# A change to a kernel

A Trainium2 kernel in raw Bass. Each change is traced through the code before it is run; then its result is given, and at the end why.

## The inputs

From the reference program:

~~~python
D_MODEL = 1024
BATCH = 1
SEQ = 256
DEPTH = 2
CHUNK = 64
D_MIX = D_MODEL
D_LRU = D_MIX // 2
LRU_BLOCKS = 8
LRU_BLOCK = D_LRU // LRU_BLOCKS
CONV_WIDTH = 4
LRU_C = 8.0
D_ATTN = D_MIX - D_LRU
HEAD_DIM = 64
N_Q_HEADS = D_ATTN // HEAD_DIM
N_KV_HEADS = 2
Q_PER_KV = N_Q_HEADS // N_KV_HEADS
D_KV = N_KV_HEADS * HEAD_DIM
WINDOW = 128
WINDOW_CHUNKS = WINDOW // CHUNK
BAND = WINDOW_CHUNKS * CHUNK
ROT_DIM = HEAD_DIM // 4
ROPE_THETA = 500000.0
MASK_VALUE = -1e30
OFF_GATE = D_LRU
OFF_Q = 2 * D_LRU
OFF_K = OFF_Q + D_ATTN
OFF_V = OFF_K + D_KV
D_IN = OFF_V + D_KV
D_FF = 2816
N_EXPERTS = 8
TOP_K = 2
D_FF_EXPERT = 2816
MOE_BLOCK = 256
N_DENSE = (DEPTH + 1) // 2
N_MOE = DEPTH // 2
DEEPNORM_ALPHA = (2 * DEPTH) ** 0.25
DEEPNORM_BETA = (8 * DEPTH) ** -0.25
LN_EPS = 1e-5
kernel_name = 'hybrid_rglru_swa_moe_deepnorm'
F32 = jnp.float32
~~~

The reference program's inputs, by name, type and shape:

~~~text
x: float32 [1, 256, 1024]
ln1_g: float32 [2, 1024]
ln1_b: float32 [2, 1024]
w_in: float32 [2, 1024, 1792]
conv_w: float32 [2, 4, 512]
conv_b: float32 [2, 512]
lru_wa: float32 [2, 8, 64, 64]
lru_ba: float32 [2, 512]
lru_wx: float32 [2, 8, 64, 64]
lru_bx: float32 [2, 512]
lru_lambda: float32 [2, 512]
attn_sink: float32 [2, 8]
w_out: float32 [2, 1024, 1024]
ln2_g: float32 [2, 1024]
ln2_b: float32 [2, 1024]
ffn_w_gate: float32 [1, 1024, 2816]
ffn_w_up: float32 [1, 1024, 2816]
ffn_w_down: float32 [1, 2816, 1024]
router_w: float32 [1, 1024, 8]
router_b: float32 [1, 8]
exp_w_gate: float32 [1, 8, 1024, 2816]
exp_w_up: float32 [1, 8, 1024, 2816]
exp_w_down: float32 [1, 8, 2816, 1024]
~~~

## The kernel

This version passes the check below. Parts that the changes do not touch are left out, as marked.

~~~python
from contextlib import ExitStack
import numpy as np
import concourse.bass as bass
from concourse import mybir
F32 = mybir.dt.float32
F32R = mybir.dt.float32r
I32 = mybir.dt.int32
U32 = mybir.dt.uint32
ALU = mybir.AluOpType
ACT = mybir.ActivationFunctionType
AX = mybir.AxisListType.X
P = 128
T = 256
NT = T // P
D = 1024
KT = D // P
DEPTH = 2
DLRU = 512
CT = DLRU // P
TAPS = 4
HD = 64
NH = 8
NKV = 2
CH = 64
ROT = 16
F = 2816
FC = 256
NCH = F // FC
NE = 8
ALPHA = float((2 * DEPTH) ** 0.25)
EPS = 1e-5
BIG = 1.0e6
PW = 2048
RING = 11
SPLIT = 3
HW = PW // 2
MIXP = 11
FFP = 3 * NCH
STREAM = 2 * MIXP + FFP
NPIECE = STREAM + NE * FFP
FFORDER = [("A", 0), ("B", 0)]
# ... lines 42 to 44 left out
STEP = {kc: i for i, kc in enumerate(FFORDER)}
H_AT = {STEP[("B", c)] + 1: c for c in range(NCH)}
T_AFTER = {(STEP[("A", 1)] if c == 0 else STEP[("D", c - 1)]): c for c in range(NCH - 1)}
HT_AT = {i + 1: c for i, c in T_AFTER.items()}
T_MID = STEP[("D", NCH - 2)]
SCAT_AFTER = {3: 0, 9: 1}
ACC_AT = {4: (0, 0), 7: (0, 1), 10: (1, 0), 13: (1, 1)}
ST_AFTER = 10
ST_AT = 11
S_AT = 14
GATHER_AFTER = {17: 0, 20: 1}
XG_AT = FFP - 1
WARM = {"start": 8, "mixer": 2, "dense": 12, "last_mixer": 18, "tile": 20, "split": 9, "rank": 10, "slots": 5}
POOL_PIECES = (MIXP + 1, MIXP + FFP + 1)
CHANW = TAPS * CT + 4 * CT
PARW = CHANW + 2 * NH
class Steps:
    def __init__(self, eng, sem):
        self.eng, self.sem, self.base, self.k = eng, sem, 0, 0
    def link(self, ins):
        self.mark(ins)
        self.settle()
    def mark(self, ins):
        self.k += 1
        ins.then_inc(self.sem, 1)
    def settle(self):
        self.eng.wait_ge(self.sem, self.base + self.k)
def build(nc, W, x_d, par_d, wbd_d, gb_d, cst_d, rt_d, out_d):
    with ExitStack() as ctx:
        def sb(name, shape, dt=F32):
            return ctx.enter_context(nc.sbuf_tensor(name, shape, dt))
        def sem(name):
            return ctx.enter_context(nc.semaphore(name))
        raw = sb("raw", [P, RING, PW])
# ... lines 79 to 82 left out
        al = sb("al", [P, KT * T], F32R)
        hth = sb("hth", [P, NT, FC], F32R)
        htl = sb("htl", [P, NT, FC], F32R)
        ident = sb("ident", [P, P])
        par = sb("par", [P, DEPTH, PARW])
        cs = sb("cs", [P, NT, 2, ROT])
        nsp = sb("nsp", [P, 5, DEPTH, CT])
        sm = sb("sm", [P, 4, 16])
        bnst = sb("bnst", [P, NT, 2, 6])
        mv = sb("mv", [P, NT, 2])
        rstd = sb("rstd", [P, NT])
        njob_i = sb("njob_i", [P, 1], I32)
        junk = sb("junk", [P, 9])
        with nc.sbuf_tensor("scr", [P, 10384], F32) as scr:
            pass
        rtab = sb("rtab", [P, 3 * P + KT * NE + NE])
        msc = sb("msc", [P, 224])
        S = sb("S", [P, NT, P], F32R)
        ST = sb("ST", [P, NT, P], F32R)
        xnh = sb("xnh", [P, NT, D], F32R)
        xnl = sb("xnl", [P, NT, D], F32R)
        he = sb("he", [P, FC])
        yh = sb("yh", [P, D], F32R)
        acc = sb("acc", [P, NT, D])
        yl = sb("yl", [P, D], F32R)
        xTh = ah[:, :].rearrange("p (k t) -> p k t", k=KT)
        xTl = al[:, :].rearrange("p (k t) -> p k t", k=KT)
        xgh = ah[:, 0:KT * P].rearrange("p (k s) -> p k s", k=KT)
        xgl = al[:, 0:KT * P].rearrange("p (k s) -> p k s", k=KT)
        def region(first, n, pat=None, **kw):
            r = scr[:, first:first + n]
            return r.rearrange(pat, **kw) if pat else r
        wbd = region(0, 1024, pat="p (g c n) -> p g c n", g=2, c=CT)
        avec = region(0, 1024, pat="p (c t) -> p c t", c=CT)
# ... lines 117 to 125 left out
        gb = region(6160, 2048, pat="p (a n) -> p a n", a=2)
# ... lines 127 to 139 left out
        def small(first, n, pat=None, **kw):
            r = msc[:, first:first + n]
            return r.rearrange(pat, **kw) if pat else r
# ... lines 143 to 148 left out
        mk = small(96, 16, "p (t e) -> p t e", t=NT)
        tw = small(112, 8, "p (a t) -> p a t", a=4)
        wt = small(120, 2 * 18, "p (t e) -> p t e", t=NT)
        ps_ = small(156, 2 * 18, "p (t e) -> p t e", t=NT)
        wc = small(192, 2)
        pc = small(194, 2)
        cm = small(196, 2)
        far = small(200, 16, "p (t e) -> p t e", t=NT)
        hbuf = ((hth[:, :, :], htl[:, :, :]),
                tuple(a[:, 0:NT * FC].rearrange("p (t n) -> p t n", t=NT) for a in (yh, yl)))
        ysc = raw[:, RING - 1, D:2 * D]
        y32 = raw[:, RING - 1, 0:D]
        gbx = x[:, :, :]
        bank = ctx.enter_context(nc.psum_tensor("bank", [P, 8, 512], F32))
        raw_in = [sem(f"raw_in{s}") for s in range(RING)]
        first_in = sem("first_in")
        hi_rdy = sem("hi_rdy")
        lo_rdy = sem("lo_rdy")
        pool_lo = sem("pool_lo")
        used = sem("piece_used")
        x_in = [sem(f"x_in{t}") for t in range(NT)]
        ident_in = sem("ident_in")
        cs_in = sem("cs_in")
        par_in = sem("par_in")
        wbd_in = sem("wbd_in")
        gb_in = sem("gb_in")
        rt_in = sem("rt_in")
        warm_rdy = sem("warm_rdy")
        x_rdy = sem("x_rdy")
        xT_ps = sem("xT_ps")
        xTh_rdy = sem("xTh_rdy")
# ... lines 180 to 193 left out
        sq_rdy = sem("sq_rdy")
        ylru_rdy = sem("ylru_rdy")
        yh_rdy = sem("yh_rdy")
        yl_rdy = sem("yl_rdy")
        s_ps = sem("s_ps")
        s_max = sem("s_max")
        s_exp = sem("s_exp")
        es_rdy = sem("es_rdy")
        y0_ps = sem("y0_ps")
        rw_h = sem("rw_h")
        rw_l = sem("rw_l")
        yh_sb = sem("yh_sb")
        xn_h = sem("xn_h")
        xn_l = sem("xn_l")
        acc0_rdy = sem("acc0_rdy")
        p_rdy = sem("p_rdy")
        pt_ps = sem("pt_ps")
        pt_sb = sem("pt_sb")
        o_ps = sem("o_ps")
        acc_done = sem("acc_done")
        wc_rdy = sem("wc_rdy")
        ysc_rdy = sem("ysc_rdy")
        acc1_rdy = sem("acc1_rdy")
        rs_rdy = sem("rs_rdy")
        xc_rdy = sem("xc_rdy")
        xs_rdy = sem("xs_rdy")
# ... lines 220 to 226 left out
        hTh_rdy = sem("hTh_rdy")
        hTl_rdy = sem("hTl_rdy")
# ... lines 229 to 245 left out
        dve_step = sem("dve_step")
        dve_tail = sem("dve_tail")
        yh_last = sem("yh_last")
        out_done = sem("out_done")
        block = ctx.enter_context(nc.Block())
        SB = (0, 1, 7, 6)
        LB = (7, 1, 0, 6)
        def xbank(t, g):
            return 6 * t + g
        @block.sync
        def _(sp):
            sp.dma_start(x[:, 0, :], x_d[0]).then_inc(x_in[0], 16)
            sp.dma_start(ident[:], cst_d[:, 0:P]).then_inc(ident_in, 16)
            sp.dma_start(raw[:, 0, 0:HW], W[0][:, 0:HW]).then_inc(first_in, 16)
            sp.dma_start(x[:, 1, :], x_d[1]).then_inc(x_in[1], 16)
            sp.dma_start(raw[:, 0, HW:PW], W[0][:, HW:PW]).then_inc(raw_in[0], 16)
            for s in range(1, RING):
                sp.dma_start(raw[:, s, :], W[s]).then_inc(raw_in[s], 16)
            rounds = NPIECE // RING
            with sp.Fori(1, rounds) as r:
                for s in range(RING):
                    sp.wait_ge(lo_rdy, r * (2 * RING) + 2 * (s + 1 - RING))
                    sp.dma_start(raw[:, s, :], W[bass.ds(r * RING + s, 1)].rearrange("a p n -> (a p) n")
                                 ).then_inc(raw_in[s], 16)
            sp.wait_ge(tab_rdy, 1)
            njob = sp.value_load(njob_i[0:1, 0:1], min_val=NE, max_val=2 * NE)
            with sp.If(njob > NE):
                with sp.Fori(rounds, njob * (FFP // RING) + STREAM // RING) as r:
                    for s in range(RING):
                        sp.wait_ge(lo_rdy, r * (2 * RING) + 2 * (s + 1 - RING))
                        sp.dma_start(raw[:, s, :],
                                     W[bass.ds(r * RING + (s - NE * FFP), 1)].rearrange("a p n -> (a p) n")
                                     ).then_inc(raw_in[s], 16)
            for s in range(2):
                sp.wait_ge(lo_rdy, njob * (2 * FFP) + 2 * (STREAM + s + 1 - RING))
                sp.dma_start(raw[:, s, 0:16], W[STREAM + s][:, 0:16]).then_inc(raw_in[s], 16)
            for t in range(NT):
                for n in range(2):
                    if t == 0:
                        sp.wait_ge(xb_rdy, n + 1)
                    else:
                        sp.wait_ge(x_rdy, 2 * (2 * DEPTH - 1) * NT + n + 1)
                    sp.dma_start(out_d[t][:, n * 512:(n + 1) * 512],
                                 acc[:, t, n * 512:(n + 1) * 512]).then_inc(out_done, 16)
            sp.wait_ge(out_done, 16 * 2 * NT)
        @block.gpsimd
        def _(pool):
            pool.dma_start(par[:], par_d).then_inc(par_in, 16)
            pool.dma_start(cs[:], cst_d[:, P:P + 64].rearrange("p (t a n) -> p t a n", t=NT, a=2)).then_inc(cs_in, 16)
            def low(p):
                for h in range(2):
                    pool.wait_ge(hi_rdy, 2 * p + h + 1)
                    nc.gpsimd.tensor_tensor(wlo[:, p % SPLIT, h * HW:(h + 1) * HW], raw[:, p % RING, h * HW:(h + 1) * HW],
                                            whi[:, p % SPLIT, h * HW:(h + 1) * HW].bitcast(F32),
                                            ALU.subtract).then_inc(pool_lo, 1)
            for l in range(DEPTH):
                if l:
                    pool.wait_ge(x_rdy, 4 * l * NT)
                pool.dma_start(scr[:, 0:1024], wbd_d[l]).then_inc(wbd_in, 16)
                if l == DEPTH - 1:
                    pool.wait_ge(ylru_rdy, 2 * DEPTH)
                    pool.dma_start(rtab[:], rt_d).then_inc(rt_in, 16)
                pool.wait_ge(pt_ps, 4 * (l + 1))
                pool.dma_start(gb.rearrange("p a n -> p (a n)"), gb_d[2 * l]).then_inc(gb_in, 16)
                if l == 0:
                    low(POOL_PIECES[0])
                pool.wait_ge(x_rdy, 2 * NT * (2 * l + 1))
                if l == 0:
                    pool.dma_start(gb.rearrange("p a n -> p (a n)"), gb_d[1]).then_inc(gb_in, 16)
                    low(POOL_PIECES[1])
                else:
                    pool.wait_ge(acc0_rdy, NT)
                    pool.dma_start(gbx.rearrange("p a n -> p (a n)"), gb_d[3]).then_inc(gb_in, 16)
                    pool.wait_ge(gb_in, 16 * 4)
                    for n in range(2):
                        pool.wait_ge(acc_done, 1)
                        pool.wait_ge(ysc_rdy, n + 1)
                        sl = acc[:, 1, n * 512:(n + 1) * 512]
                        nc.gpsimd.tensor_tensor(sl, sl, ysc[:, n * 512:(n + 1) * 512], ALU.add).then_inc(acc1_rdy, 1)
                    for n in range(2):
                        pool.wait_ge(xs_rdy, n + 1)
                        sl = acc[:, 0, n * 512:(n + 1) * 512]
                        nc.gpsimd.tensor_tensor(sl, sl, gbx[:, 1, n * 512:(n + 1) * 512], ALU.add).then_inc(xb_rdy, 1)
        @block.tensor
        def _(pe):
            def piece(p, h=1):
                if p in POOL_PIECES:
                    pe.wait_ge(pool_lo, 2 * POOL_PIECES.index(p) + h + 1)
                else:
                    pe.wait_ge(lo_rdy, 2 * p + h + 1)
            def transpose_x(ph, t):
                for g in range(2):
                    if ph == 0:
                        pe.wait_ge(x_in[t], 16)
                        pe.wait_ge(ident_in, 16)
                    else:
                        pe.wait_ge(x_rdy, 2 * (NT * (ph - 1) + t) + g + 1)
                    for k in range(4):
                        last = nc.tensor.transpose(bank[:, xbank(t, g), k * P:(k + 1) * P],
                                                   x[:, t, (4 * g + k) * P:(4 * g + k + 1) * P], ident[:])
                    last.then_inc(xT_ps, 1)
            def keep_warm(n, b, src=ah[:, 4 * T:4 * T + 512]):
                for _ in range(n):
                    nc.tensor.matmul(bank[:, b, :], src[:, 0:P], src, start=True, stop=True)
            def split_ready(ph, t, g):
                pe.wait_ge(xTl_rdy, 4 * ph + 2 * t + g + 1)
            def three(out, sh, sl, mh, ml, first, last):
                nc.tensor.matmul(out, sh, mh, start=first, stop=False, skip_group_check=True)
                nc.tensor.matmul(out, sh, ml, start=False, stop=False, skip_group_check=True)
                return nc.tensor.matmul(out, sl, mh, start=False, stop=last, skip_group_check=True)
            def mixer(l):
                p0 = l * (MIXP + FFP)
                def wslot(p):
                    s = p % SPLIT
                    return (whi[:, s, :].rearrange("p (k n) -> p k n", k=KT),
                            wlo[:, s, :].rearrange("p (k n) -> p k n", k=KT))
                def channels(p, b):
                    piece(p)
                    wh, wl = wslot(p)
                    for c in range(2):
                        for k in range(KT):
                            last = three(bank[:, b, c * T:(c + 1) * T], wh[:, k, c * P:(c + 1) * P],
                                         wl[:, k, c * P:(c + 1) * P], xTh[:, k, :], xTl[:, k, :], k == 0, k == KT - 1)
                            if c and k % 4 == 3:
                                last.then_inc(used, 1)
                def rows(p, b, t, first=False):
                    wh, wl = wslot(p)
                    for k in range(KT):
                        if k % 4 == 0:
                            if first:
                                split_ready(2 * l, t, k // 4)
                            piece(p, k // 4)
                        last = three(bank[:, b, t * 256:(t + 1) * 256], xTh[:, k, t * P:(t + 1) * P],
                                     xTl[:, k, t * P:(t + 1) * P], wh[:, k, :], wl[:, k, :], k == 0, k == KT - 1)
                        if t == NT - 1 and k % 4 == 3:
                            last.then_inc(used, 1)
                def gates(cp):
                    pe.wait_ge(wbd_in, 16 * (l + 1))
                    pe.wait_ge(uc_rdy, CT * l + 2 * cp + 2)
                    for g in range(2):
                        b = cp if g == 0 else 7 - cp
                        for c in range(2):
                            last = nc.tensor.matmul(bank[:, b, c * T:(c + 1) * T], wbd[:, g, 2 * cp + c, :],
                                                    uc[:, 2 * cp + c, :], start=True, stop=True)
                        last.then_inc(gate_ps, 1)
# ... lines 391 to 404 left out
                def heads(j):
                    return lambda t, k: (xTh[:, 2 * j + k, t * P:(t + 1) * P], xTl[:, 2 * j + k, t * P:(t + 1) * P])
# ... lines 407 to 474 left out
            def down(p, act_t, first, last_piece, t):
                for k in range(2):
                    piece(p, k)
                    last = downmm(p % SPLIT, k, act_t(t, k), first and k == 0, last_piece and k == 1, t)
                    if t == NT - 1:
                        last.then_inc(used, 1)
                if last_piece and t == 0:
                    last.then_inc(y0_ps, 1)
# ... lines 483 to 496 left out
            def gate_up(slot, half, k, th, tl, t, b):
                wh = whi[:, slot, k * 512:(k + 1) * 512]
                wl = wlo[:, slot, k * 512:(k + 1) * 512]
                kk = 4 * half + k
                return three(bank[:, b, :], th[:, kk, t * P:(t + 1) * P], tl[:, kk, t * P:(t + 1) * P],
                             wh, wl, kk == 0, kk == KT - 1)
            def transpose_h(src, nt):
                for t in range(nt):
                    for k in range(2):
                        last = nc.tensor.transpose(bank[:, 6 + t, k * P:(k + 1) * P], src(t, k), ident[:])
                last.then_inc(hT_ps, 1)
            def dense():
                def gate_up_tile(i, half, t):
                    for k in range(4):
                        if k % 2 == 0:
                            piece(MIXP + i, k // 2)
                        last = gate_up((MIXP + i) % SPLIT, half, k, xTh, xTl, t, t)
                        if i == 1 and t == 0:
                            if k == 1:
                                transpose_x(1, 1)
                            if k == 3:
                                last.then_inc(gu0_ps, 1)
                        if t == NT - 1 and k % 2:
                            last.then_inc(used, 1)
                def turn_h(c):
                    pe.wait_ge(h_rdy, NT * (c + 1))
                    if c:
                        pe.wait_ge(hTl_rdy, c)
                    transpose_h(lambda t, k: hs[:, t, k * P:(k + 1) * P], NT)
# ... lines 526 to 532 left out
                for i, (kind, c) in enumerate(FFORDER):
                    if i < 2:
                        continue
                    for t in range(NT):
                        if kind == "D":
# ... lines 538 to 540 left out
                            down(MIXP + i, lambda t, k: (hh[:, t, k * P:(k + 1) * P], hl[:, t, k * P:(k + 1) * P]),
                                 c == 0, c == NCH - 1, t)
                        else:
                            if kind == "A":
                                pe.wait_ge(h_rdy, NT * (c - 1) + t + 1)
                            gate_up_tile(i, "AB".index(kind), t)
                        if i == T_MID and t == 0:
                            turn_h(NCH - 1)
                    if i in T_AFTER:
                        turn_h(T_AFTER[i])
            def gather(b):
                for k in range(4):
                    kk = 4 * b + k
                    for n, (t, a) in enumerate(((0, xnh), (0, xnl), (1, xnh), (1, xnl))):
                        last = nc.tensor.matmul(bank[:, 4 + b, k * P:(k + 1) * P], a[:, t, kk * P:(kk + 1) * P],
                                                S[:, t, :], start=(n == 0), stop=(n == 3))
                last.then_inc(xg_ps, 1)
            def scatter(t, n, b):
                nc.tensor.matmul(bank[:, b, :], ST[:, t, :], yh[:, n * 512:(n + 1) * 512], start=True, stop=False)
                nc.tensor.matmul(bank[:, b, :], ST[:, t, :], yl[:, n * 512:(n + 1) * 512], start=False,
                                 stop=True).then_inc(sc_ps, 1)
            def router():
                keep_warm(WARM["last_mixer"], 6)
                transpose_x(3, 0)
                keep_warm(WARM["tile"], 6, htl[:, :, :].rearrange("p t n -> p (t n)"))
                transpose_x(3, 1)
                keep_warm(WARM["split"], 3, htl[:, :, :].rearrange("p t n -> p (t n)"))
                split_ready(3, 1, 1)
                pe.wait_ge(rw_l, 1)
                for k in range(KT):
                    nc.tensor.matmul(bank[0:2 * NE, 2, 0:T], rw2[:, k].rearrange("p a e -> p (a e)"), xTh[:, k, :],
                                     start=k == 0, stop=False, skip_group_check=True)
                    last = nc.tensor.matmul(bank[0:NE, 2, 0:T], rw2[:, k, 0, :], xTl[:, k, :], start=False,
                                            stop=k == KT - 1, skip_group_check=True)
                last.then_inc(lgT_ps, 1)
                pe.wait_ge(lgT_sb, 1)
                for t in range(NT):
                    nc.tensor.transpose(bank[:, 3, 3 * NE + 2 * t * NE:3 * NE + 2 * (t + 1) * NE],
                                        lgs[0:2 * NE, t * P:(t + 1) * P], ident[0:2 * NE, 0:2 * NE]).then_inc(lg_ps, 1)
                keep_warm(WARM["rank"], 4)
                pe.wait_ge(mk_rdy, 1)
                nc.tensor.matmul(bank[:, 3, 0:NE], tri, mk[:, 0, :], start=True, stop=True)
                nc.tensor.matmul(bank[:, 3, NE:2 * NE], ones, mk[:, 0, :], start=True, stop=False)
                nc.tensor.matmul(bank[:, 3, NE:2 * NE], tri, mk[:, 1, :], start=False, stop=True)
                nc.tensor.matmul(bank[:, 3, 2 * NE:3 * NE], ones, mk[:, 0, :], start=True, stop=False)
                nc.tensor.matmul(bank[:, 3, 2 * NE:3 * NE], ones, mk[:, 1, :], start=False,
                                 stop=True).then_inc(pos_ps, 1)
                keep_warm(WARM["slots"], 4)
            mixer(0)
            dense()
            mixer(1)
            router()
            pe.wait_ge(S_rdy, 1)
            pe.wait_ge(xn_l, 2)
            gather(0)
            gather(1)
            pe.wait_ge(tab_rdy, 1)
            njob = pe.value_load(njob_i[0:1, 0:1], min_val=NE, max_val=2 * NE)
            hb, sb0 = NCH, NT * NCH
            with pe.Fori(0, njob) as j:
                def turn_h(c):
                    pe.wait_ge(h_rdy, j * NCH + (sb0 + c + 1))
                    pe.wait_ge(hTl_rdy, j * NCH + (hb + c))
                    transpose_h(lambda t, k: he[:, k * P:(k + 1) * P], 1)
                for i, (kind, c) in enumerate(FFORDER):
                    slot = (STREAM + i) % SPLIT
                    for h in range(2):
# ... lines 608 to 620 left out
                        last.then_inc(used, 1)
                        if i == T_MID and h == 0:
                            turn_h(NCH - 1)
                    if i in T_AFTER:
                        turn_h(T_AFTER[i])
                    if i in SCAT_AFTER:
                        t = SCAT_AFTER[i]
                        if t == 0:
                            pe.wait_ge(yl_sb, j + 1)
                            pe.wait_ge(st_sb, j + 1)
                        else:
                            pe.wait_ge(acc_rdy, j * 4 + 2)
                        scatter(t, 0, 4)
                        scatter(t, 1, 5)
                    if i == ST_AFTER:
                        for t in range(NT):
                            last = nc.tensor.transpose(bank[:, 7, t * P:(t + 1) * P], S[:, t, :].bitcast(F32), ident[:])
                        last.then_inc(st_ps, 1)
                    if i in GATHER_AFTER:
                        pe.wait_ge(acc_rdy, j * 4 + 4)
                        pe.wait_ge(S_rdy, j + 2)
                        gather(GATHER_AFTER[i])
            pe.wait_ge(st_sb, njob + 1)
            for t in range(NT):
                for n in range(2):
                    if t == 0:
                        pe.wait_ge(yh_last, n + 1)
                    nc.tensor.matmul(bank[:, LB[2 * t + n], :], ST[:, t, :].bitcast(F32), y32[:, n * 512:(n + 1) * 512],
                                     start=True, stop=True).then_inc(sc_ps, 1)
        @block.scalar
        def _(act):
            def hi_half(p, h):
                if p == 0 and h == 0:
                    act.wait_ge(first_in, 16)
                elif p == 0 or h == 0:
                    act.wait_ge(raw_in[p % RING], 16 * (p // RING + 1))
                if p >= SPLIT:
                    act.wait_ge(used, 2 * (p - SPLIT) + h + 1)
                nc.scalar.activation(whi[:, p % SPLIT, h * HW:(h + 1) * HW], raw[:, p % RING, h * HW:(h + 1) * HW],
                                     ACT.Copy).then_inc(hi_rdy, 1)
            def hi(p):
                for h in range(2):
                    hi_half(p, h)
            def split_x(ph, t):
                for g in range(2):
                    act.wait_ge(xT_ps, 4 * ph + 2 * t + g + 1)
                    nc.scalar.activation(xTh[:, 4 * g:4 * g + 4, t * P:(t + 1) * P],
                                         bank[:, xbank(t, g), :].rearrange("p (k t) -> p k t", k=4),
                                         ACT.Copy).then_inc(xTh_rdy, 1)
            def std(ph, split):
                if ph % 2:
                    nc.scalar.activation(junk[:, ph:ph + 1], ident[:, 0:1], ACT.Sqrt)
                for t in range(NT):
                    act.wait_ge(var_rdy, NT * ph + t + 1)
                    nc.scalar.activation(rstd[:, t:t + 1], mv[:, t, 1:2], ACT.Sqrt).then_inc(std_rdy, 1)
                    if split:
                        split_x(ph + 1, t)
                    if ph == 2:
                        act.wait_ge(x_rdy, 2 * (2 * NT + t + 1))
                        nc.scalar.activation(xnh[:, t, :], x[:, t, :], ACT.Copy).then_inc(xn_h, 1)
            def mixer(l):
                p0 = l * (MIXP + FFP)
                if l == 0:
                    act.wait_ge(nsp_rdy, 1)
                    nc.scalar.activation(nsp[:, 2], nsp[:, 1], ACT.Exp, scale=-1.0).then_inc(nsp_e, 1)
                    split_x(0, 0)
                    hi_half(0, 0)
                    split_x(0, 1)
                    hi_half(0, 1)
                    hi(1)
                hi(p0 + 2)
                def rows_out(j, b, o):
                    act.wait_ge(used, 2 * (p0 + j + 1))
                    nc.scalar.activation(qkv[:, :, o * 256:(o + 1) * 256],
                                         bank[:, b, :].rearrange("p (t n) -> p t n", t=NT),
                                         ACT.Copy).then_inc(qkv_sb, 1)
                    hi(p0 + j + 3)
                def sigmoids(cp):
                    for g in range(2):
                        b = cp if g == 0 else 7 - cp
                        act.wait_ge(gate_ps, 4 * l + 2 * cp + g + 1)
                        for c in range(2):
                            o = TAPS * CT + (1 + g) * CT + 2 * cp + c
                            last = nc.scalar.activation(ri[:, g, 2 * cp + c, :], bank[:, b, c * T:(c + 1) * T],
                                                        ACT.Sigmoid, bias=par[:, l, o:o + 1])
                        last.then_inc(sig_rdy, 1)
                rows_out(0, 2, 0)
                for j in range(2):
                    act.wait_ge(used, 2 * (p0 + j + 2))
                    nc.scalar.activation(up[:, 2 * j:2 * j + 2, TAPS:TAPS + T],
                                         bank[:, j, :].rearrange("p (c t) -> p c t", c=2), ACT.Copy).then_inc(u_sb, 1)
                    hi(p0 + 4 + j)
                rows_out(3, 3, 1)
# ... lines 714 to 724 left out
                def gelu(j):
                    act.wait_ge(used, 2 * (p0 + 6 + j))
                    nc.scalar.activation(gel[:, 2 * j:2 * j + 2, :],
                                         bank[:, 5 + j, :].rearrange("p (c t) -> p c t", c=2),
                                         ACT.Gelu_apprx_tanh).then_inc(gelu_rdy, 1)
                for b in range(2):
                    act.wait_ge(qT_ps, 3 * l + b + 1)
                    nc.scalar.activation(qT[:, 2 * b:2 * b + 2, :], bank[:, 3 + b, :].rearrange("p (r t) -> p r t", r=2),
                                         ACT.Copy).then_inc(qT_sb, 1)
                act.wait_ge(qT_ps, 3 * l + 3)
                nc.scalar.activation(kT[:, :, CH:CH + T], bank[:, 2, :].rearrange("p (g t) -> p g t", g=NKV),
                                     ACT.Copy).then_inc(qT_sb, 1)
                act.wait_ge(v_rdy, l + 1)
                nc.scalar.activation(ri[:, 0], tmp[:], ACT.Sqrt).then_inc(sq_rdy, 1)
                gelu(0)
                act.wait_ge(used, 2 * (p0 + 7))
                for g in range(2):
                    act.wait_ge(ylru_rdy, 2 * l + g + 1)
                    nc.scalar.activation(xTh[:, 2 * g:2 * g + 2, :], tmp[:, 2 * g:2 * g + 2, :],
                                         ACT.Copy).then_inc(yh_rdy, 1)
                    if g == 0:
                        gelu(1)
# ... lines 747 to 758 left out
                for b in range(4):
                    act.wait_ge(pt_ps, 4 * l + b + 1)
                    nc.scalar.activation(pt[:, b], bank[:, SB[b], :].rearrange("p (r q) -> p r q", r=4),
                                         ACT.Copy).then_inc(pt_sb, 1)
                for g in range(2):
                    act.wait_ge(o_ps, 2 * l + g + 1)
                    nc.scalar.activation(xTh[:, 4 + 2 * g:6 + 2 * g, :],
                                         bank[:, g, :].rearrange("p (r t) -> p r t", r=2), ACT.Copy).then_inc(yh_rdy, 1)
                for j in range(2):
                    hi(p0 + 10 + j)
                nc.scalar.activation(junk[:, 2 * l:2 * l + 1], ident[:, 0:1], ACT.Sqrt)
                hi(p0 + 12)
                if l == DEPTH - 1:
                    act.wait_ge(rt_in, 16)
                    nc.scalar.activation(rw2[:, :, 0, :], rw.rearrange("p (k e) -> p k e", k=KT),
                                         ACT.Copy).then_inc(rw_h, 1)
                std(2 * l, True)
            def dense():
                def high_h(c):
                    act.wait_ge(hT_ps, c + 1)
                    nc.scalar.activation(hbuf[c % 2][0], bank[:, 6:8, 0:FC], ACT.Copy).then_inc(hTh_rdy, 1)
                nc.scalar.activation(junk[:, 4:5], ident[:, 0:1], ACT.Silu)
                for i in range(FFP):
# ... lines 782 to 795 left out
                        high_h(NCH - 1)
                    hi_half(MIXP + i + 2, 1)
                std(1, True)
            mixer(0)
            dense()
            mixer(1)
            act.wait_ge(lgT_ps, 1)
            nc.scalar.activation(lgs[0:2 * NE, :], bank[0:2 * NE, 2, 0:T], ACT.Copy).then_inc(lgT_sb, 1)
            nc.scalar.activation(junk[:, 6:7], ident[:, 0:1], ACT.Exp)
            act.wait_ge(tw_in, 1)
            nc.scalar.activation(tw[:, 1, :], tw[:, 0, :], ACT.Exp).then_inc(tw_e, 1)
            for t in range(NT):
                nc.scalar.activation(acc[:, t, :], x[:, t, :], ACT.Copy, scale=ALPHA).then_inc(acc0_rdy, 1)
            def split_rows(j):
                for b in range(2):
                    act.wait_ge(xg_ps, 2 * j + (b + 1))
                    nc.scalar.activation(xgh[:, 4 * b:4 * b + 4], bank[:, 4 + b, :].rearrange("p (k s) -> p k s", k=4),
                                         ACT.Copy).then_inc(xgh_rdy, 1)
            split_rows(0)
            act.wait_ge(tab_rdy, 1)
            njob = act.value_load(njob_i[0:1, 0:1], min_val=NE, max_val=2 * NE)
            hb = NCH
            with act.Fori(0, njob) as j:
                def high_h(c):
                    act.wait_ge(hT_ps, j * NCH + (hb + c + 1))
                    nc.scalar.activation(hth[:, c % 2, :], bank[:, 6, 0:FC], ACT.Copy).then_inc(hTh_rdy, 1)
                def silu(c):
                    act.wait_ge(used, j * (2 * FFP) + 2 * (STREAM + STEP[("B", c)] + 1))
                    act.wait_ge(hT_ps, j * NCH + (hb + c))
                    nc.scalar.activation(he[:], bank[:, c % 2, 0:FC], ACT.Silu).then_inc(silu_rdy, 1)
                nc.scalar.activation(junk[:, 5:6], ident[:, 0:1], ACT.Silu)
                for i in range(FFP):
                    if i == 0:
                        act.wait_ge(used, j * (2 * FFP) + 2 * STREAM)
                        nc.scalar.activation(yh[:], bank[:, 2:4, :].rearrange("p b n -> p (b n)"),
                                             ACT.Copy).then_inc(yh_sb, 1)
                    if i in H_AT and H_AT[i]:
                        silu(H_AT[i])
                    if i in HT_AT:
                        high_h(HT_AT[i])
                    if i == ST_AT:
                        act.wait_ge(st_ps, j + 1)
                        nc.scalar.activation(ST[:], bank[:, 7, 0:2 * P].rearrange("p (t n) -> p t n", t=NT),
                                             ACT.Copy).then_inc(st_sb, 1)
                    if i == XG_AT:
                        split_rows(j + 1)
                    q = STREAM + i + 2
                    act.wait_ge(raw_in[q % RING], j * (16 * FFP // RING) + 16 * (q // RING + 1))
                    for h in range(2):
                        act.wait_ge(used, j * (2 * FFP) + (2 * (q - SPLIT) + h + 1))
                        nc.scalar.activation(whi[:, q % SPLIT, h * HW:(h + 1) * HW],
                                             raw[:, q % RING, h * HW:(h + 1) * HW], ACT.Copy).then_inc(hi_rdy, 1)
                        if i == T_MID and h == 0:
                            high_h(NCH - 1)
# ... lines 850 to 852 left out
            for n in range(2):
                nc.scalar.activation(y32[:, n * 512:(n + 1) * 512], bank[:, 2 + n, :], ACT.Copy).then_inc(yh_last, 1)
            nc.scalar.activation(junk[:, 3:4], ident[:, 0:1], ACT.Sqrt)
            for n in range(2):
# ... lines 857 to 863 left out
            for n in range(2):
                act.wait_ge(xc_rdy, n + 1)
                sl = acc[:, 0, n * 512:(n + 1) * 512]
                nc.scalar.activation(sl, sl, ACT.Copy, scale=rstd[:, 0:1]).then_inc(xs_rdy, 1)
            act.wait_ge(var_rdy, 3 * NT + 2)
            nc.scalar.activation(rstd[:, 1:2], mv[:, 1, 1:2], ACT.Sqrt).then_inc(std_rdy, 1)
        @block.vector
        def _(dve):
            chain = Steps(dve, dve_step)
            link = chain.link
            V = nc.vector
            def lo_half(p, h):
                after_pool = h == 0 and p - 1 in POOL_PIECES
                if after_pool:
                    dve.wait_ge(pool_lo, 2 * POOL_PIECES.index(p - 1) + 2)
                dve.wait_ge(hi_rdy, 2 * p + h + 1)
                V.tensor_tensor(wlo[:, p % SPLIT, h * HW:(h + 1) * HW], raw[:, p % RING, h * HW:(h + 1) * HW],
                                whi[:, p % SPLIT, h * HW:(h + 1) * HW].bitcast(F32),
                                ALU.subtract).then_inc(lo_rdy, 3 if after_pool else 1)
            def lo(p):
                for h in range(2):
                    lo_half(p, h)
            def split_x(ph, t):
                for g in range(2):
                    dve.wait_ge(xTh_rdy, 4 * ph + 2 * t + g + 1)
                    V.tensor_tensor(xTl[:, 4 * g:4 * g + 4, t * P:(t + 1) * P],
                                    bank[:, xbank(t, g), :].rearrange("p (k t) -> p k t", k=4),
                                    xTh[:, 4 * g:4 * g + 4, t * P:(t + 1) * P].bitcast(F32),
                                    ALU.subtract).then_inc(xTl_rdy, 1)
            def low_x(t):
                dve.wait_ge(xn_h, t + 1)
                V.tensor_tensor(xnl[:, t, :], x[:, t, :], xnh[:, t, :].bitcast(F32), ALU.subtract).then_inc(xn_l, 1)
            def norm(ph, last_piece):
                src, g2 = (acc, gbx) if ph == 3 else (x, gb)
                def residual(t):
                    if t == 0:
                        dve.wait_ge(y0_ps, ph + 1)
                    else:
                        dve.wait_ge(used, 2 * last_piece)
                    marks = []
                    for n in range(2):
                        sl = x[:, t, n * 512:(n + 1) * 512]
                        V.scalar_tensor_tensor(sl, sl, ALPHA, bank[:, 2 + 2 * t + n, :], ALU.mult,
                                               ALU.add).then_inc(chain.sem, 1)
                        chain.k += 1
                        marks.append(chain.base + chain.k)
                    return marks
                def stats(t, marks):
                    for n in range(2):
                        if marks:
                            dve.wait_ge(chain.sem, marks[n])
                        V.bn_stats(bnst[:, t, n, :], src[:, t, n * 512:(n + 1) * 512]).then_inc(chain.sem, 1)
                        chain.k += 1
                    dve.wait_ge(chain.sem, chain.base + chain.k)
                    link(V.bn_aggr(mv[:, t, :], bnst[:, t].rearrange("p a b -> p (a b)")))
                    V.tensor_scalar_add(mv[:, t, 1:2], mv[:, t, 1:2], EPS).then_inc(var_rdy, 1)
                def scale(t):
                    dve.wait_ge(gb_in, 16 * (ph + 1))
                    marks = []
                    for n in range(2):
                        sl = src[:, t, n * 512:(n + 1) * 512]
                        V.scalar_tensor_tensor(sl, sl, mv[:, t, 0:1], g2[:, 0, n * 512:(n + 1) * 512],
                                               ALU.subtract, ALU.mult).then_inc(chain.sem, 1)
                        chain.k += 1
                        marks.append(chain.base + chain.k)
                    dve.wait_ge(std_rdy, NT * ph + t + 1)
                    link(V.reciprocal(rstd[:, t:t + 1], rstd[:, t:t + 1]))
                    for n in range(2):
                        sl = src[:, t, n * 512:(n + 1) * 512]
                        dve.wait_ge(chain.sem, marks[n])
                        V.scalar_tensor_tensor(sl, sl, rstd[:, t:t + 1], g2[:, 1, n * 512:(n + 1) * 512],
                                               ALU.mult, ALU.add).then_inc(x_rdy, 1)
                if ph == 3:
                    return stats, scale
                stats(0, residual(0))
                scale(0)
                marks = residual(1)
                if ph < 2:
                    split_x(ph + 1, 0)
                stats(1, marks)
                scale(1)
                if ph == 2:
                    split_x(ph + 1, 0)
                split_x(ph + 1, 1)
                if ph == 2:
                    for t in range(NT):
                        low_x(t)
            def softplus():
                dve.wait_ge(par_in, 16)
                lam = par[:, :, TAPS * CT + 3 * CT:TAPS * CT + 4 * CT]
                link(V.tensor_scalar(nsp[:, 0], lam, -1.0, None, ALU.mult))
                V.tensor_tensor(nsp[:, 1], nsp[:, 0], lam, ALU.max).then_inc(nsp_rdy, 1)
            def softplus_series():
                dve.wait_ge(nsp_e, 1)
                y, s, s2, q = nsp[:, 2], nsp[:, 3], nsp[:, 4], nsp[:, 1]
                link(V.tensor_scalar(s2, y, 2.0, None, ALU.add))
                link(V.reciprocal(s2, s2))
                link(V.tensor_tensor(s, y, s2, ALU.mult))
                link(V.tensor_tensor(s2, s, s, ALU.mult))
# ... lines 963 to 970 left out
            def mixer(l):
# ... lines 972 to 1037 left out
                def low_y(g):
                    dve.wait_ge(yh_rdy, 4 * l + g + 1)
                    V.tensor_tensor(xTl[:, 2 * g:2 * g + 2, :], tmp[:, 2 * g:2 * g + 2, :],
                                    xTh[:, 2 * g:2 * g + 2, :].bitcast(F32), ALU.subtract).then_inc(yl_rdy, 1)
                dve.wait_ge(sq_rdy, l + 1)
                link(V.tensor_tensor(ri[:, 1], ri[:, 1], ri[:, 0], ALU.mult))
# ... lines 1044 to 1055 left out
                for b in range(4):
# ... lines 1057 to 1066 left out
                    V.tensor_scalar(sm[:, 1, 4 * b:4 * b + 4], m, -1.0, None, ALU.mult).then_inc(s_max, 1)
                V.tensor_tensor(sm[:, 3, :], sink, sm[:, 0, :], ALU.subtract).then_inc(s_max, 1)
                dve.wait_ge(es_rdy, l + 1)
                for b in range(4):
# ... lines 1071 to 1081 left out
                for g in range(2):
                    dve.wait_ge(yh_rdy, 4 * l + 3 + g)
                    V.tensor_tensor(xTl[:, 4 + 2 * g:6 + 2 * g, :], bank[:, g, :].rearrange("p (r t) -> p r t", r=2),
                                    xTh[:, 4 + 2 * g:6 + 2 * g, :].bitcast(F32), ALU.subtract).then_inc(yl_rdy, 1)
                for j in range(2):
                    lo(p0 + 10 + j)
                if l == DEPTH - 1:
                    dve.wait_ge(rw_h, 1)
                    V.tensor_tensor(rw2[:, :, 1, :], rw.rearrange("p (k e) -> p k e", k=KT),
                                    rw2[:, :, 0, :].bitcast(F32), ALU.subtract).then_inc(rw_l, 1)
                norm(2 * l, p0 + MIXP)
            def dense():
                def low_h(c):
                    dve.wait_ge(hTh_rdy, c + 1)
                    hh, hl = hbuf[c % 2]
                    V.tensor_tensor(hl, bank[:, 6:8, 0:FC], hh.bitcast(F32), ALU.subtract).then_inc(hTl_rdy, 1)
                for i in range(FFP):
                    tiles = [0] if i == 0 else [] if i not in H_AT else range(0 if H_AT[i] else 1, NT)
# ... lines 1100 to 1123 left out
            chain.settle()
            V.tensor_tensor(tw[:, 0, :], mx8[:, :, 1], mx8[:, :, 0], ALU.subtract).then_inc(tw_in, 1)
            link(V.tensor_copy(ixf[:], ix8[:].bitcast(U32)))
            for a in range(2):
# ... lines 1128 to 1151 left out
            def one_hot(j):
                link(V.tensor_copy(pc.unsqueeze(2), ps_[:, :, bass.ds(j, 1)]))
                for t in range(NT):
                    ins = V.tensor_scalar(S[:, t, :], iota, pc[:, t:t + 1], None, ALU.is_equal)
                ins.then_inc(S_rdy, 1)
            def split_rows(j):
                for b in range(2):
                    dve.wait_ge(xgh_rdy, 2 * j + (b + 1))
                    V.tensor_tensor(xgl[:, 4 * b:4 * b + 4], bank[:, 4 + b, :].rearrange("p (k s) -> p k s", k=4),
                                    xgh[:, 4 * b:4 * b + 4].bitcast(F32), ALU.subtract).then_inc(xgl_rdy, 1)
            def add_up(count, t, n, b):
                dve.wait_ge(sc_ps, count)
                sl = acc[:, t, n * 512:(n + 1) * 512]
                V.scalar_tensor_tensor(sl, bank[:, b, :], wc[:, t:t + 1], sl, ALU.mult, ALU.add).then_inc(acc_rdy, 1)
# ... lines 1166 to 1174 left out
            LINKS = 2
            with dve.Fori(0, njob) as j:
                chain.base, chain.k = j * LINKS + c0, 0
                def make_h(c):
                    dve.wait_ge(silu_rdy, j * NCH + (sb0 + c + 1))
                    V.tensor_tensor(he[:], he[:], bank[:, c % 2, FC:2 * FC], ALU.mult).then_inc(h_rdy, 1)
                def low_h(c):
                    dve.wait_ge(hTh_rdy, j * NCH + (hb + c + 1))
                    V.tensor_tensor(htl[:, c % 2, :], bank[:, 6, 0:FC], hth[:, c % 2, :].bitcast(F32),
                                    ALU.subtract).then_inc(hTl_rdy, 1)
                for i in range(FFP):
                    if i == 0:
                        dve.wait_ge(yh_sb, j + 1)
                        V.tensor_tensor(yl[:], bank[:, 2:4, :].rearrange("p b n -> p (b n)"), yh[:].bitcast(F32),
                                        ALU.subtract).then_inc(yl_sb, 1)
                    if i == 3:
                        link(V.tensor_copy(wc.unsqueeze(2), wt[:, :, bass.ds(j, 1)]))
# ... lines 1192 to 1201 left out
                    for h in range(2):
                        dve.wait_ge(hi_rdy, j * (2 * FFP) + (2 * q + h + 1))
                        V.tensor_tensor(wlo[:, q % SPLIT, h * HW:(h + 1) * HW], raw[:, q % RING, h * HW:(h + 1) * HW],
                                        whi[:, q % SPLIT, h * HW:(h + 1) * HW].bitcast(F32),
                                        ALU.subtract).then_inc(lo_rdy, 1)
                        if i == T_MID and h == 0:
                            low_h(NCH - 1)
# ... lines 1209 to 1224 left out
            stats(0, None)
            dve.wait_ge(gb_in, 16 * 4)
            for n in range(2):
                sl = acc[:, 0, n * 512:(n + 1) * 512]
                V.scalar_tensor_tensor(sl, sl, mv[:, 0, 0:1], gbx[:, 0, n * 512:(n + 1) * 512],
                                       ALU.subtract, ALU.mult).then_inc(xc_rdy, 1)
                if n == 0:
                    dve.wait_ge(std_rdy, 3 * NT + 1)
# ... lines 1233 to 1236 left out
def pack_weights(v):
    W = np.empty((NPIECE, P, PW), np.float32)
    at = 0
    def ff(wg, wu, wd, at):
        g = wg.reshape(2, 4, P, NCH, FC)
        u = wu.reshape(2, 4, P, NCH, FC)
        d = wd.reshape(NCH, 2, P, D)
        for i, (kind, c) in enumerate(FFORDER):
            if kind == "D":
                W[at + i] = d[c].transpose(1, 0, 2).reshape(P, PW)
            else:
                h = "AB".index(kind)
                dst = W[at + i].reshape(P, 4, 2, FC)
                dst[:, :, 0] = g[h, :, :, c].transpose(1, 0, 2)
                dst[:, :, 1] = u[h, :, :, c].transpose(1, 0, 2)
# ... lines 1252 to 1268 left out
def kernel(**inputs):
# ... lines 1270 to 1272 left out
    W = pack_weights(v)
# ... lines 1274 to 1287 left out
    gb = np.empty((2 * DEPTH, P, 2, D), np.float32)
# ... lines 1289 to 1309 left out
    aps = [nc.dram_tensor(k, a.shape, F32, kind="ExternalInput").ap() for k, a in arrays.items()]
    out = nc.dram_tensor("out_d", (NT, P, D), F32, kind="ExternalOutput").ap()
# ... lines 1312 to 1315 left out
~~~

## The check

Each version is built for the chip and then run in the instruction-level simulator with its race detector on. The run must end, and the outputs must be finite and agree with the reference within bounds. A version can fail by a data race, a semaphore race, a deadlock, NaN or inf, wrong values, a read of memory that it has not written, or a refusal by the build. The simulator fills memory that was never written with NaN and refuses most reads of bytes that still belong to an earlier tile.

## Change 1, to the kernel above

~~~diff
--- before.py
+++ after.py
@@ -97,10 +97,9 @@
             pass
         rtab = sb("rtab", [P, 3 * P + KT * NE + NE])
         msc = sb("msc", [P, 224])
-        S = sb("S", [P, NT, P], F32R)
+        S = sb("S", [P, NT, P])
         ST = sb("ST", [P, NT, P], F32R)
-        xnh = sb("xnh", [P, NT, D], F32R)
-        xnl = sb("xnl", [P, NT, D], F32R)
+        gbx = sb("gbx", [P, NT, D])
         he = sb("he", [P, FC])
         yh = sb("yh", [P, D], F32R)
         acc = sb("acc", [P, NT, D])
@@ -158,7 +157,6 @@
                 tuple(a[:, 0:NT * FC].rearrange("p (t n) -> p t n", t=NT) for a in (yh, yl)))
         ysc = raw[:, RING - 1, D:2 * D]
         y32 = raw[:, RING - 1, 0:D]
-        gbx = x[:, :, :]
         bank = ctx.enter_context(nc.psum_tensor("bank", [P, 8, 512], F32))
         raw_in = [sem(f"raw_in{s}") for s in range(RING)]
         first_in = sem("first_in")
@@ -203,8 +201,6 @@
         rw_h = sem("rw_h")
         rw_l = sem("rw_l")
         yh_sb = sem("yh_sb")
-        xn_h = sem("xn_h")
-        xn_l = sem("xn_l")
         acc0_rdy = sem("acc0_rdy")
         p_rdy = sem("p_rdy")
         pt_ps = sem("pt_ps")
@@ -315,7 +311,7 @@
                     low(POOL_PIECES[1])
                 else:
                     pool.wait_ge(acc0_rdy, NT)
-                    pool.dma_start(gbx.rearrange("p a n -> p (a n)"), gb_d[3]).then_inc(gb_in, 16)
+                    pool.dma_start(gbx[:, :, :].rearrange("p a n -> p (a n)"), gb_d[3]).then_inc(gb_in, 16)
                     pool.wait_ge(gb_in, 16 * 4)
                     for n in range(2):
                         pool.wait_ge(acc_done, 1)
@@ -551,9 +547,9 @@
             def gather(b):
                 for k in range(4):
                     kk = 4 * b + k
-                    for n, (t, a) in enumerate(((0, xnh), (0, xnl), (1, xnh), (1, xnl))):
-                        last = nc.tensor.matmul(bank[:, 4 + b, k * P:(k + 1) * P], a[:, t, kk * P:(kk + 1) * P],
-                                                S[:, t, :], start=(n == 0), stop=(n == 3))
+                    for t in range(NT):
+                        last = nc.tensor.matmul(bank[:, 4 + b, k * P:(k + 1) * P], x[:, t, kk * P:(kk + 1) * P],
+                                                S[:, t, :], start=t == 0, stop=t == NT - 1, is_transpose=True)
                 last.then_inc(xg_ps, 1)
             def scatter(t, n, b):
                 nc.tensor.matmul(bank[:, b, :], ST[:, t, :], yh[:, n * 512:(n + 1) * 512], start=True, stop=False)
@@ -591,7 +587,6 @@
             mixer(1)
             router()
             pe.wait_ge(S_rdy, 1)
-            pe.wait_ge(xn_l, 2)
             gather(0)
             gather(1)
             pe.wait_ge(tab_rdy, 1)
@@ -634,7 +629,7 @@
                         scatter(t, 1, 5)
                     if i == ST_AFTER:
                         for t in range(NT):
-                            last = nc.tensor.transpose(bank[:, 7, t * P:(t + 1) * P], S[:, t, :].bitcast(F32), ident[:])
+                            last = nc.tensor.transpose(bank[:, 7, t * P:(t + 1) * P], S[:, t, :], ident[:])
                         last.then_inc(st_ps, 1)
                     if i in GATHER_AFTER:
                         pe.wait_ge(acc_rdy, j * 4 + 4)
@@ -675,9 +670,6 @@
                     nc.scalar.activation(rstd[:, t:t + 1], mv[:, t, 1:2], ACT.Sqrt).then_inc(std_rdy, 1)
                     if split:
                         split_x(ph + 1, t)
-                    if ph == 2:
-                        act.wait_ge(x_rdy, 2 * (2 * NT + t + 1))
-                        nc.scalar.activation(xnh[:, t, :], x[:, t, :], ACT.Copy).then_inc(xn_h, 1)
             def mixer(l):
                 p0 = l * (MIXP + FFP)
                 if l == 0:
@@ -805,6 +797,7 @@
             act.wait_ge(tw_in, 1)
             nc.scalar.activation(tw[:, 1, :], tw[:, 0, :], ACT.Exp).then_inc(tw_e, 1)
             for t in range(NT):
+                act.wait_ge(x_rdy, 2 * (2 * NT + t + 1))
                 nc.scalar.activation(acc[:, t, :], x[:, t, :], ACT.Copy, scale=ALPHA).then_inc(acc0_rdy, 1)
             def split_rows(j):
                 for b in range(2):
@@ -890,11 +883,8 @@
                                     bank[:, xbank(t, g), :].rearrange("p (k t) -> p k t", k=4),
                                     xTh[:, 4 * g:4 * g + 4, t * P:(t + 1) * P].bitcast(F32),
                                     ALU.subtract).then_inc(xTl_rdy, 1)
-            def low_x(t):
-                dve.wait_ge(xn_h, t + 1)
-                V.tensor_tensor(xnl[:, t, :], x[:, t, :], xnh[:, t, :].bitcast(F32), ALU.subtract).then_inc(xn_l, 1)
             def norm(ph, last_piece):
-                src, g2 = (acc, gbx) if ph == 3 else (x, gb)
+                src, g2 = (acc, gbx[:, :, :]) if ph == 3 else (x, gb)
                 def residual(t):
                     if t == 0:
                         dve.wait_ge(y0_ps, ph + 1)
@@ -945,9 +935,6 @@
                 if ph == 2:
                     split_x(ph + 1, 0)
                 split_x(ph + 1, 1)
-                if ph == 2:
-                    for t in range(NT):
-                        low_x(t)
             def softplus():
                 dve.wait_ge(par_in, 16)
                 lam = par[:, :, TAPS * CT + 3 * CT:TAPS * CT + 4 * CT]
~~~

### Trace

1. The hunks, in order.
- Allocation: `S` changes from F32R to F32. `xnh` and `xnl` go, and `gbx` becomes its own [P, NT, D] F32 tensor.
- The alias `gbx = x[:, :, :]` goes.
- Semaphores `xn_h` and `xn_l` go.
- Pool: the fourth `gb_in` DMA targets the new `gbx`.
- `gather`: four F32R matmuls per 128 columns become two F32 matmuls of `x` by `S` with `is_transpose=True`, banks 4 and 5.
- PE: `pe.wait_ge(xn_l, 2)` goes. The transpose of `S` drops its bitcast.
- Scalar: the `xnh` copies and their `x_rdy` wait leave `std`, and an `x_rdy` wait enters the `acc` loop.
- Vector: `low_x` and its calls go. `norm` takes `gbx[:, :, :]`.

2. Space. Removed: 2 tensors of 2*1024*4 = 8192 bytes, 16384 per partition. Added: 8192. The total shrinks by 8 KiB, so it fits if the old one did.

3. Names. Do any printed lines still use `xnh`, `xnl`, `xn_h` or `xn_l`? Their users were `gather`, `std`, `low_x` and the PE wait, all edited. The uses of `gbx` index three dimensions: `gbx[:, 1, n * 512:(n + 1) * 512]` on Pool, `gbx[:, 0, ...]` on Vector, and `g2[:, 0, ...]` and `g2[:, 1, ...]` in `norm`. The DMA rearranges `gbx[:, :, :]`. All of these work on a tensor handle.

4. Types. `S` is written by `V.tensor_scalar(S[:, t, :], iota, pc[:, t:t + 1], None, ALU.is_equal)` into F32, legal. Printed readers are the gather and the transpose feeding `st_ps`, both now all F32: `x` F32, `S` F32, `bank` F32, `ident` F32. The output dtype equals the input dtype, as a transpose requires. `ST` stays F32R and is written by a scalar Copy, so `scatter` keeps matching operands. Some Vector lines around the tables are left out; a use of `S` there is not guessed at.

5. Arithmetic of the new gather. Stationary is `x[:, t, kk*128:(kk+1)*128]`, moving is `S[:, t, :]`. The product is out[column, slot] = sum over tokens of x[token, column]*S[token, slot], the same orientation as `nc.tensor.transpose(out, x..., ident)` in `transpose_x`. `S[:, t, :]` holds at most one 1 per slot column, since each slot of a job belongs to at most one token. A slot whose token lies in tile 1 has an all-zero column in tile 0.

6. Does the pair of tiles add up? Trip k = 0, b = 0: t = 0 has `start=True, stop=False` on bank 4 columns 0 to 127; t = 1 has `start=False, stop=True` on the same columns. Each slot that holds a token needs value + 0 or 0 + value. If transpose mode overwrote, every slot of tile-0 tokens would become 0 and the values would be wrong. The Trainium skill's PSUM page says that a PE transpose of 1- or 2-byte elements never accumulates, and separately that an fp32 transpose did set `has_written` on its outputs. The elements here are 4 bytes, so the no-accumulate statement does not cover them. The general flag rule then adds where the bit is set. The page gives no direct measurement of an accumulating fp32 transpose, so this stays a residual risk.

7. Bit clearing between groups. k = 1 starts with `start=True` and clears the bits of bank 4 across all quadrants, but k = 0 has already had both of its matmuls, and data are not cleared. k = 3 is the same. Bank 5 repeats with b = 1. No group is open when another starts.

8. Is the moving operand legal? A partial permutation is not the identity. The skill describes the mode as data against identity and names no refusal for another matrix. With 0/1 entries and finite `x`, either multiplication or selection gives zero for an empty column. A builder check on this cannot be read from the printed lines.

9. The removed `pe.wait_ge(xn_l, 2)`: who orders `x` before the first gather? `transpose_x(3, t)` waits `x_rdy` at `2*(2*2+t)+g+1`, that is 9, 10, 11, 12. By ph 2, `x_rdy` totals 3 phases * 4 = 12, so both tiles are complete before the gather, and PE passed those waits earlier. The `xn_l` wait also implied that `split_x(3, 1)` had finished on Vector; `split_ready(3, 1, 1)` waits `xTl_rdy` 4*3+2+1+1 = 16 directly. Bank 4 was last read by the ph 2 `residual(1)`, before `x_rdy` 11. Nothing is left bare there.

10. Overwriting `x` while the job loop gathers. Gathers now read `x` on trip j = 0, in a middle trip, and on the last trip (after i = 17 and i = 20). Had `gbx` still aliased `x`, the fourth DMA after `acc0_rdy` 2 would destroy it. The separate `gbx` removes that writer, and the last norm works on `acc`. No printed line writes `x` after `x_rdy` 12.

11. The new scalar wait. For t = 0 it is `2*(4+1)` = 10, for t = 1 it is 12. Both are reached by Vector in `norm(2, ...)`, which needs `std_rdy` 5 and 6 from `std(2, True)`, issued earlier on Scalar. No cycle results. Increments 13 and 14 come only with the final scale of tile 1, and a wait of at least 12 is met monotonically.

12. `gb_in`. The third load is awaited by Vector at 48 before x_rdy can reach 12. The fourth is issued after `acc0_rdy` 2, which follows `x_rdy` 12. No two of these loads fill the same count at once. Readers of `gbx` wait for 64: Pool directly, Vector through `dve.wait_ge(gb_in, 16 * 4)`, and those on the new tensor see written bytes.

13. Removed Scalar ordering. `std` at ph 2 no longer waits `x_rdy` before `lgT_ps`. The next Scalar write, `lgs`, follows `lgT_ps`, which PE raises after `xTl_rdy` 16, hence after the `x_rdy` increments up to 12. `xgh` overwrites `ah` only after `xg_ps`, which follows PE's router reads, and Vector's reads of `xTh` ended by `xTl_rdy` 16. `xgl` is written by Vector after `xgh_rdy`, after the router's `xTl` reads.

14. `S` reuse in the loop. `one_hot(j + 1)` lines are untouched and their placement is left out. The PE instructions that read `S` keep their places and their `st_ps` and `xg_ps` signals, `last` being the t = 1 matmul of k = 3, after every other one in program order; matmuls complete in order.

15. Weighing. Ordering, space, names and coverage hold in the printed lines. The riskiest new access is the two-tile transpose-mode accumulation into banks 4 and 5; the line that carries it is `start=t == 0, stop=t == NT - 1, is_transpose=True` on 4-byte data, with the flag rule adding on set bits. If that is not honoured, the outcome would be wrong values, or a refusal by the build. The forecast is a pass, with that doubt kept.

Verdict before the run: it passes the check (chance of passing: 66 in 100).

### Result

The version failed with a data race.

~~~text
RaceCondition: Single-core race (core 0)
WRITE(yl) without proper synchronization with prior op WRITE(scr) that updates gb_in to 32, but this WRITE only waited on gb_in >= 16. The prior op is SDMA packets on SWDGE queue 0 (qPoolDynamic) engines 0,1,2,3,4,5,6,7,8,9,10,11,12,13,14,15 (#4 on engine 0).
Prior Instruction I-352 :  PL DMACopy wait:S[x_rdy]>=4 out=[dt.float32@scr_set+6160:[[10384, 128], [1, 2048]]] in=[dt.float32@gb_d_set+262144:[[2048, 128], [1, 2048]]] queue=qPoolDynamic mode=Copy oob_is_err=True cce_op=AluOpType.bypass single_packet=False ant_dge_precooked=False  update:S[gb_in]+=16
Current Instruction I-4933 : DVE TensorTensor wait:S[hTh_rdy]>=2 out=[dt.float32r@yl_set:[[1024, 128], [1, 512]]] in=[dt.float32@bank_set+3072:[[4096, 128], [512, 2], [1, 256]], dt.float32@yh_set:[[1024, 128], [1, 512]]] op=AluOpType.subtract  update:S[hTl_rdy]++1
~~~

## Trying a fix

The message sets a Vector write of `yl`, the first 512 columns that `low_h` uses through `hbuf`, against the Pool DMA that fills `scr` columns 6160 to 8207, the region `gb`, and brings `gb_in` to 32. The Vector write knows only `gb_in` 16. `scr` is released at once by its `with ... pass`, so the tensors from `rtab` on lie over it. In 4-byte columns, `ST` ends at 1192. Before the change `yh` began at 5544 and `yl` at 8616; their first 512 columns missed `gb`. Replacing `xnh` and `xnl`, 4096 columns, by `gbx`, 2048, moved `yl` to 6568, inside the live `gb`. Waiting for the DMA would leave `low_h` destroying gamma and beta. The repair can restore the offsets; 2048 spacer columns after `gbx` also return `he`, `yh` and `acc` to their tested places.

~~~diff
--- before.py
+++ after.py
@@ -101,4 +101,5 @@
         ST = sb("ST", [P, NT, P], F32R)
         gbx = sb("gbx", [P, NT, D])
+        spacer = sb("spacer", [P, NT, D])
         he = sb("he", [P, FC])
         yh = sb("yh", [P, D], F32R)
~~~

`gbx` takes the old place of `xnh`, 1192 to 3239, and the spacer that of `xnl`, so `yl` starts at 8616 again, past the end of `gb` at 8208. The overlay ends at 9640, within the 10384 columns of `scr`, so the total need not grow. The fourth `gb_in` load follows `acc0_rdy` 2, long after the mixer regions below it are dead. The doubt left is the accumulation in transpose mode with `S` as moving operand, which the race may have hidden. Chance of passing: 77 in 100.

The patched version stopped with an error in the simulator.

~~~text
ValueError: In transpose mode, column 0 of the moving operand is all 0s. The simulator models that only in float32, bfloat16, float16 or float8e3/e4/e5, and not where a float32 transpose adds to what PSUM holds (start=False)
~~~

### A second try, on top of the first

The first try's fault is gone: no race on `yl` is reported, and another fault that it hid now shows. The message names a transpose-mode matmul whose moving operand has an all-zero column 0 and which adds to PSUM with `start=False`. That is `gather` at t = 1: `S[:, 1, :]` has a zero column for every slot whose token lies in tile 0, and `start=t == 0` is then False. The change's `is_transpose=True` set it off. Here the sum over two tiles uses that pair, so the flags stay and the mode goes. A plain float32 matmul of `x` by `S` gives the same orientation, sums over tokens, and takes zero columns as ordinary data. It still reads `x` directly, without `xnh` and `xnl`. The transposes of `S` use `ident`, whose columns are not zero.

~~~diff
--- before.py
+++ after.py
@@ -551,5 +551,5 @@
                     for t in range(NT):
                         last = nc.tensor.matmul(bank[:, 4 + b, k * P:(k + 1) * P], x[:, t, kk * P:(kk + 1) * P],
-                                                S[:, t, :], start=t == 0, stop=t == NT - 1, is_transpose=True)
+                                                S[:, t, :], start=t == 0, stop=t == NT - 1)
                 last.then_inc(xg_ps, 1)
             def scatter(t, n, b):
~~~

Both operands are F32, as in the gates and the last scatter, which already run as plain matmuls. Each 128-column group opens and closes before the next one starts, so clearing bits in banks 4 and 5 harms nothing. No count or semaphore changes. With one 1 per slot at most, the product should stay within the bounds. The remaining risk lies in the job loop and the tail, which the stopped run may not have reached, including the new `gbx` accesses. Chance of passing: 88 in 100.

The patched version passed the check.

The run confirms that restored offsets and plain float32 matmuls in `gather` pass together; the patched version was not run on a chip. The patch cures both faults and adds no wait. It gives up `is_transpose=True`, a part of the change, and keeps 2048 unused columns.

The first try says `low_h` would be "destroying gamma and beta". Columns 6568 to 7079 lie in `gb[:, 0]`, which multiplies; `gb[:, 1]`, which is added, starts at 7184. Its forecast that the mixer regions below `gbx` are dead rests partly on left-out lines.

## Why change 1 failed

A tensor context that is closed at once frees its bytes while its views live on: `with nc.sbuf_tensor("scr", [P, 10384], F32) as scr: pass`, then `region(...)`. Before the change only the offsets kept the dense phase's use of `yh` and `yl` clear of `gb`; no wait did.

A chip would be harmed: `low_h` writes `yl` for odd c up to 9, before `norm(1)` reads `gb`. A write after the load spoils the multipliers, and a load after a write can spoil `yl`.

The second rule comes from the simulator's refusal: an all-zero column in the moving operand of a float32 transpose is modelled only where the transpose does not add to PSUM. A plain matmul has no such limit, and the kernel's own `gather` used plain matmuls.

The trace in hindsight. Step 2 went wrong. It treated the allocation hunk as a sum: "The total shrinks by 8 KiB, so it fits if the old one did." The offsets of the later tensors decide, and the `with ... as scr: pass` block with its `region(...)` views shows that they share bytes with `scr`. The tensors up to the end of `ST` and the 9640 columns in all even lie within the 10384 of `scr`, so the sum saved nothing there.

Step 12 checked the `gb_in` counts between loads and readers of `gb`, but not writers of the same bytes under another name. Step 15's statement that ordering and space hold falls with it.

Steps 6 and 8 doubted the right line. Step 6 kept the two-tile sum in transpose mode as a risk, and step 8 saw the empty columns but let them pass as zeros. The second run refused the two together, in the simulator and not in the build. The patched version passes without the mode; what a chip does with an accumulating float32 transpose stays open.

To carry over. When a change adds, drops or resizes a tensor allocated after a block that is closed early and still used through views, recompute the offsets of all later tensors and compare each early use with the live regions of the closed block. When it turns a matmul into a transpose, check apart from that whether the mode is supported with a moving operand that has empty columns and with `start=False`.
